# A change to a kernel

A Trainium2 kernel in Tile for eight cores. Each change is traced through the code before it is run; then its result is given, and at the end why.

## The inputs

From the reference program:

~~~python
D_MODEL = 2048
BATCH = 1
SEQ = 256
DEPTH = 2
N_META = 16
ATTN_HEADS = 16
ATTN_HEAD_DIM = 64
ATTN_WIDTH = ATTN_HEADS * ATTN_HEAD_DIM
Q_BLOCK = 128
CONV_WIDTH = D_MODEL - ATTN_WIDTH
CONV_K = 3
PROJ_WIDTH = 3 * ATTN_WIDTH + ATTN_HEADS + 3 * CONV_WIDTH
S5_GROUP = 16
S5_GROUPS = D_MODEL // S5_GROUP
S5_STATE = 64
S5_MIN_DECAY = 1e-4
S5_DT_MIN = 1e-3
S5_DT_MAX = 1e-1
FFN_HIDDEN = int(math.ceil(8 * D_MODEL / 3 / 256) * 256)
NORM_EPS = 1e-6
N_EVEN = (DEPTH + 1) // 2
N_ODD = DEPTH // 2
kernel_name = "fox_shortconv_s5_hybrid_trunk"
~~~

The reference program's inputs, by name, type and shape, before any split over the cores:

~~~text
x: bfloat16 [1, 256, 2048]
meta_tokens: bfloat16 [16, 2048]
norm_g: bfloat16 [2, 4, 2048]
ab_w_in: bfloat16 [1, 2048, 6160]
ab_b_f: bfloat16 [1, 16]
ab_conv_w: bfloat16 [1, 3, 1024]
ab_conv_b: bfloat16 [1, 1024]
ab_w_o: bfloat16 [1, 2048, 2048]
s5_a_re: bfloat16 [1, 128, 64]
s5_a_im: bfloat16 [1, 128, 64]
s5_log_step: bfloat16 [1, 128]
s5_b_re: bfloat16 [1, 128, 64, 16]
s5_b_im: bfloat16 [1, 128, 64, 16]
s5_c_re: bfloat16 [1, 128, 16, 64]
s5_c_im: bfloat16 [1, 128, 16, 64]
s5_d: bfloat16 [1, 2048]
s5_w_glu1: bfloat16 [1, 2048, 2048]
s5_w_glu2: bfloat16 [1, 2048, 2048]
ffn_w_gate: bfloat16 [2, 2048, 5632]
ffn_w_up: bfloat16 [2, 2048, 5632]
ffn_w_down: bfloat16 [2, 5632, 2048]
~~~

## The kernel

This version passes the check below. Parts that the changes do not touch are left out, as marked.

~~~python
import numpy as np
from concourse import mybir, bass
from concourse.masks import make_identity
AF = mybir.ActivationFunctionType
ALU = mybir.AluOpType
AX = mybir.AxisListType
BF = mybir.dt.bfloat16
F32 = mybir.dt.float32
AXES = ("core_a", "core_b", "hbm")
L = 272
LR = 256
NCH = 34
LNEXP = "natural_log_exp_and_others"
EPS = 1e-6
def input_shard_spec():
    ax = AXES
    return {
        "ab_b_f": (None, ax),
        "ab_conv_w": (None, None, ax),
        "ab_conv_b": (None, ax),
        "ab_w_o": (None, None, ax),
        "s5_a_re": (None, ax, None),
# ... lines 23 to 30 left out
        "s5_w_glu2": (None, None, ax),
        "ffn_w_gate": (None, None, ax),
        "ffn_w_up": (None, None, ax),
        "ffn_w_down": (None, None, ax),
    }
def _consts():
    c = np.zeros((128, 266 + 44), np.float32)
    p = np.arange(128)
    c[:, 0:128] = np.where(p[None, :] <= p[:, None], 0.0, -1e30)
    for g in range(8):
        c[:, 128 + g] = (p // 16 == g)
    for a in range(2):
        c[:, 136 + a] = (p // 64 == a)
    c[:, 138:266] = ((p[:, None] % 32) // 16 == p[None, :] // 64)
    for a in range(2):
        c[:, 308 + a] = ((p % 32) // 16 == a)
    c[:, 266:275] = np.arange(9)
    c[:, 275:308] = 8.0 * np.arange(1, 34)
    e = np.zeros((24, 3, 128), np.float32)
    for i in range(3):
        e[i::3, i] = 1.0 / 2048.0
    return c, e
def kernel(tc, ins, outs):
    nc = tc.nc
    V, S, P, T, SY = nc.vector, nc.scalar, nc.gpsimd, nc.tensor, nc.sync
    GROUP = [list(range(8))]
    out = outs[0]
    def tt(eng, o, a, b, op):
        return eng.tensor_tensor(out=o, in0=a, in1=b, op=op)
    def mul(eng, o, a, b):
        return tt(eng, o, a, b, ALU.mult)
    def add(eng, o, a, b):
        return tt(eng, o, a, b, ALU.add)
    def sub(eng, o, a, b):
        return tt(eng, o, a, b, ALU.subtract)
    def ts(eng, o, a, s1, op0, s2=None, op1=None):
        if op1 is None:
            return eng.tensor_scalar(out=o, in0=a, scalar1=s1, scalar2=None, op0=op0)
        return eng.tensor_scalar(out=o, in0=a, scalar1=s1, scalar2=s2, op0=op0, op1=op1)
    def stt(o, a, s, b, op0, op1, **kw):
        return V.scalar_tensor_tensor(out=o, in0=a, scalar=s, in1=b, op0=op0, op1=op1, **kw)
    def act(o, a, f, **kw):
        return S.activation(out=o, in_=a, func=f, **kw)
    import contextlib
    stack = contextlib.ExitStack()
    with stack:
        cp = stack.enter_context(tc.sbuf_pool(name="const", bufs=1))
# ... lines 78 to 81 left out
        def big(tag, name, shape, dt=BF):
            return ap_.tile(shape, dt, name=name, tag="big" + tag, bufs=1)
        def f2(name, shape=None, dt=F32):
            return ap_.tile(shape or [128, 2, L], dt, name=name, tag="f2", bufs=5)
        def f1(name, shape=None, dt=F32):
            return ap_.tile(shape or [128, L], dt, name=name, tag="f1", bufs=13)
        def hb(name, shape=None, dt=BF):
            return ap_.tile(shape or [128, L], dt, name=name, tag="hb", bufs=8)
        def c1(name, shape, dt=F32):
            return ap_.tile(shape, dt, name=name, tag="c1", bufs=6)
        pp = stack.enter_context(tc.psum_pool(name="ps", bufs=1))
        def acc(name, dt=F32):
            return pp.tile([128, 512 if dt == F32 else 1024], dt, name=name, tag="acc", bufs=6)
        def msc(name, dt=F32):
            return pp.tile([128, 512 if dt == F32 else 1024], dt, name=name, tag="ms", bufs=2)
        stack.enter_context(tc.manual_schedule())
        wj = cp.tile([128, 512], BF, name="wj")
        def warm(n, bank=None):
            ps = (bank or msc)("warm")
            for _ in range(n):
                T.matmul(ps[:, :], lhsT=wj[:, 0:128], rhs=wj[:, :], start=True, stop=True)
        V.memset(wj[:], 0.0)
        pid = nc.partition_id()
        chain = []
        after = []
        SYNC = mybir.DependencyInfo(mybir.DependencyClass.Sync, mybir.DependencyReason.DATA)
        def ld(out, in_, w=4):
            i = SY.dma_start(out=out, in_=in_)
            while after:
                tc.add_manual_dep(i.ins, after.pop().ins.name, SYNC, reason="loads after a send")
            if len(chain) >= w:
                tc.add_manual_dep(i.ins, chain[-w].ins.name, SYNC, reason="bounded loads")
            chain.append(i)
        x01 = big("A", "x01", [128, 2, 2048])
        u0 = big("C", "u0", [128, 16, L])
        xj = big("B", "xj", [128, 2, 2048])
        xt = [x01[:, 0, :], x01[:, 1, :]]
        x2g = xj[:, 0, 0:256]
        junk = xj[:, 1, :]
        x = ins["x"][0]
        glt = cp.tile([128, 128], BF, name="glt")
        SY.dma_start(out=xt[0][0:16, :], in_=ins["meta_tokens"][:, :])
        SY.dma_start(out=xt[0][16:128, :], in_=x[0:112, :])
        SY.dma_start(out=glt[:], in_=ins["norm_g"].rearrange("l n (k p) -> (l n k) p", p=128))
        SY.dma_start(out=xt[1][:, :], in_=x[112:240, :])
        SY.dma_start(out=x2g, in_=x[240:256, :].rearrange("t (g f) -> g t f", g=8))
        carr, earr = _consts()
        ctab = nc.inline_tensor(carr)
        etab = nc.inline_tensor(earr)
        cst = cp.tile([128, carr.shape[1]], F32, name="cst")
        selst = cp.tile([24, 3, 128], F32, name="selst")
        maskg = cst[:, 128:136]
        padm = cst[:, 136:138]
        maskw = cst[:, 138:266]
        nvec = cst[:, 266:308]
        mwc = cst[:, 308:310]
        wi = ins["ab_w_in"][0].rearrange("(k p) c -> p k c", p=128)
        wfg = cp.tile([128, 16, 2], BF, name="wfg")
        w8 = [dp.tile([128, 16, 256], BF, name=f"win{i}", offset=8192 * i) for i in range(3)]
        colb = {"q": 0, "k": 1024, "v": 2048, "gc": 3072 + 16 + 1024, "xc": 3072 + 16 + 2048, "gb": 3072 + 16}
        slot = {"q": (0, 0), "k": (0, 1), "v": (1, 0), "gc": (1, 1), "xc": (2, 0), "gb": (2, 1)}
        def load_in(n):
            i, h = slot[n]
            SY.dma_start(out=w8[i][:, :, h * 128:(h + 1) * 128], in_=wi[:, :, bass.ds(pid * 128 + colb[n], 128)])
        SY.dma_start(out=wfg[:], in_=wi[:, :, bass.ds(pid * 2 + 3072, 2)])
        load_in("q")
        bfc = cp.tile([2, 1], BF, name="bfc")
        SY.dma_start(out=bfc[:], in_=ins["ab_b_f"].rearrange("o h -> h o"))
        s5ab = cp.tile([16, 128], BF, name="s5ab")
        SY.dma_start(out=s5ab[0:8, :], in_=ins["s5_a_re"][0].rearrange("(q r) p -> q (r p)", r=2))
        SY.dma_start(out=s5ab[8:16, :], in_=ins["s5_a_im"][0].rearrange("(q r) p -> q (r p)", r=2))
        lsb = cp.tile([128, 8], BF, name="lsb")
        lsv = ins["s5_log_step"].rearrange("o (q r) -> r o q", r=2)
        for r in range(2):
            SY.dma_start(out=lsb[64 * r:64 * r + 64, :], in_=lsv[r].broadcast_to([64, 8]))
        load_in("k")
        SY.dma_start(out=cst[:], in_=ctab[:, :])
        SY.dma_start(out=selst[:], in_=etab[:, :, :])
        load_in("v")
        load_in("gc")
        cwc = cp.tile([128, 4], BF, name="cwc")
        SY.dma_start(out=cwc[:, 0:3], in_=ins["ab_conv_w"][0].rearrange("j c -> c j"))
        SY.dma_start(out=cwc[:, 3:4], in_=ins["ab_conv_b"].rearrange("o c -> c o"))
        load_in("xc")
        xo = ap_.tile([128, 3, 256], BF, name="xo", tag="KB", bufs=1)
        oc = bass.ds(pid * 256, 256)
        wo = big("A", "wo", [128, 16, 256])
        wov = ins["ab_w_o"][0].rearrange("(k p) c -> p k c", p=128)
        bw = cp.tile([128, 2, 8, 16], BF, name="bw")
        cw_in = cp.tile([128, 2, 2, 64], BF, name="cw_in")
        dcol = cp.tile([128, 2], BF, name="dcol")
        g13b = cp.tile([128, 256], BF, name="g13b")
        small = [(xo[0:16, 0], ins["meta_tokens"][:, oc]), (xo[16:128, 0], x[0:112, oc]),
                 (xo[:, 1], x[112:240, oc]), (xo[0:16, 2], x[240:256, oc])]
        for ri, n in enumerate(("s5_b_re", "s5_b_im")):
            bv = ins[n][0].rearrange("(q r) p h -> r p q h", r=2)
            small += [(bw[64 * r:64 * r + 64, ri], bv[r]) for r in range(2)]
        for ri, n in enumerate(("s5_c_re", "s5_c_im")):
            small.append((cw_in[:, ri], ins[n][0].rearrange("(t g) h p -> (g h) t p", t=2)))
        small.append((dcol[:], ins["s5_d"][0].rearrange("(t p) -> p t", p=128)))
        for o_, i_ in small[:4]:
            SY.dma_start(out=o_, in_=i_)
        load_in("gb")
        for o_, i_ in small[4:]:
            SY.dma_start(out=o_, in_=i_)
        for h in range(4):
            ld(out=wo[:, 4 * h:4 * h + 4], in_=wov[:, 4 * h:4 * h + 4])
        class FfnW:
            def __init__(self, l):
                self.l = l
                self.wgu = wp.tile([128, 16, 1408], BF, name=f"wgu{l}", tag="wgu")
                self.gv = ins["ffn_w_gate"][l].rearrange("(k p) c -> p k c", p=128)
                self.uv = ins["ffn_w_up"][l].rearrange("(k p) c -> p k c", p=128)
            def hidden(self, *groups, ks=(0, 4, 8, 12), w=4):
                wgu, gv, uv = self.wgu, self.gv, self.uv
                for c0, c1_ in groups:
                    for k in ks:
                        ld(out=wgu[:, k:k + 4, c0:c1_], in_=gv[:, k:k + 4, c0:c1_], w=w)
                        ce = min(c1_, 640)
                        ld(out=wgu[:, k:k + 4, 768 + c0:768 + ce], in_=uv[:, k:k + 4, c0:ce], w=w)
            def down(self):
                l = self.l
                ld(out=self.wgu[:, :, 704:768], in_=self.uv[:, :, 640:704])
                if l == 1:
                    ld(out=g13b[:], in_=ins["norm_g"][1, 3:4, bass.ds(pid * 256, 256)].broadcast_to([128, 256]))
                wd = self.wd = dp.tile([128, 44, 256], BF, name=f"wd{l}", offset=0)
                dv = ins["ffn_w_down"][l].rearrange("(r c) n -> c r n", r=8)
                for t in range(5):
                    for r in (0, 4):
                        ld(out=wd[:, 8 * t + r:8 * t + r + 4, :], in_=dv[128 * t:128 * t + 128, r:r + 4])
                for r in range(8):
                    ld(out=wd[16 * r:16 * r + 16, 40:44, :],
                       in_=ins["ffn_w_down"][l, 704 * r + 640:704 * r + 704].rearrange("(a p) n -> p a n", a=4), w=8)
        G0, G1, G2 = (0, 256), (256, 512), (512, 704)
        F0 = FfnW(0)
        F0.hidden(G0, ks=(0,), w=2)
        identb = cp.tile([128, 128], BF, name="identb")
        make_identity(nc, identb[:])
        identf = cp.tile([128, 128], F32, name="identf")
        P.tensor_copy(out=identf[:], in_=identb[:])
        onesf = cp.tile([128, 128], F32, name="onesf")
        V.memset(onesf[:], 1.0)
        maskb = cp.tile([128, 128], BF, name="maskb")
        invd = cp.tile([8, 128], F32, name="invd")
        V.memset(invd[:], 1.0 / 2048.0)
        onesb = cp.tile([128, 1], BF, name="onesb")
        V.memset(onesb[:], 1.0)
        e3 = cp.tile([128, 3, 3], BF, name="e3")
# ... lines 230 to 232 left out
        epsc = cp.tile([128, 1], F32, name="epsc")
        V.memset(epsc[:], EPS)
        ones1 = f1("ones1", [2, L])
        V.memset(ones1[:], 1.0)
        hpi = cp.tile([128, 1], F32, name="hpi")
        V.memset(hpi[:], float(np.pi / 2))
        sel = cp.tile([66, 2, 128], BF, name="sel")
        negc3 = hb("negc3", [66, L])
        P.memset(negc3[:], 0.0)
        P.memset(sel[:], 0.0)
        for h in range(2):
            for b in (0, 32, 64):
                P.tensor_copy(out=sel[b:b + 2, h, :], in_=identf[b:b + 2, b + h:b + h + 1].to_broadcast([2, 128]))
        zc = f1("zc", [128, L + 2])
        P.memset(zc[:, 0:2], 0.0)
        S.preload_act_table_set(LNEXP)
        t8 = lambda n: cp.tile([128, 8], F32, name=n)
        MAGIC = 12582912.0
        P1, P2 = 6.28125, 0.0019350051879882812
        P3 = float(2 * np.pi - P1 - P2)
        def s5_a():
            abp = msc("abp", BF)
            T.transpose(abp[:, 0:16], s5ab[:], identb[0:16, 0:16])
            ab = cp.tile([128, 2, 8], F32, name="ab")
            S.copy(out=ab[:].rearrange("p a b -> p (a b)"), in_=abp[:, 0:16])
            lam = t8("lam")
            ts(P, lam[:], ab[:, 0], -1e-4, ALU.min)
            dl = t8("dl")
            act(dl[:], lsb[:], AF.Exp)
            x1, ang = t8("x1"), t8("ang")
            mul(P, x1[:], lam[:], dl[:])
            mul(P, ang[:], ab[:, 1], dl[:])
            kq, rg = t8("kq"), t8("rg")
            ts(P, kq[:], ang[:], float(1.0 / (2 * np.pi)), ALU.mult)
            ts(P, kq[:], kq[:], MAGIC, ALU.add)
            ts(P, kq[:], kq[:], -MAGIC, ALU.add)
            for c in (P1, P2, P3):
                ts(P, rg[:], kq[:], -c, ALU.mult)
                add(P, ang[:], ang[:], rg[:])
            ts(P, ang[:], ang[:], 3.1415925, ALU.min, -3.1415925, ALU.max)
            mn = cp.tile([128, 9, 8], F32, name="mn")
            mul(P, mn[:], nvec[:, 0:9].unsqueeze(2).to_broadcast([128, 9, 8]), x1[:].unsqueeze(1).to_broadcast([128, 9, 8]))
            return ab, lam, x1, ang, mn
        def s5_t(ab, lam, x1, ang, mn):
            at = cp.tile([128, 42, 8], F32, name="at")
            kt = f2("kt", [128, 42, 8])
            mul(P, at[:], nvec.unsqueeze(2).to_broadcast([128, 42, 8]), ang[:].unsqueeze(1).to_broadcast([128, 42, 8]))
            ts(P, kt[:], at[:], float(1.0 / (2 * np.pi)), ALU.mult)
            ts(P, kt[:], kt[:], MAGIC, ALU.add)
            ts(P, kt[:], kt[:], -MAGIC, ALU.add)
            kw = f2("kw", [128, 42, 8])
            for c in (P1, P2, P3):
                ts(P, kw[:], kt[:], -c, ALU.mult)
                add(P, at[:], at[:], kw[:])
            ts(P, at[:], at[:], 3.1415925, ALU.min, -3.1415925, ALU.max)
            return ab, lam, x1, mn, at
        def s5_sin(ab, lam, x1, mn, at):
            tab = cp.tile([128, 2, 42, 8], F32, name="tab")
            sh = t8("sh")
            S.preload_act_table_set("silu_and_others")
            th = t8("th")
            act(th[:], x1[:], AF.Tanh, scale=0.5)
            act(tab[:, 1], at[:], AF.Sin)
            act(sh[:], at[:, 1], AF.Sin, scale=0.5)
            act(at[:], at[:], AF.Abs)
            act(tab[:, 0], at[:], AF.Sin, scale=-1.0, bias=hpi[:])
            S.preload_act_table_set(LNEXP)
            return ab, lam, th, mn, tab, sh
        def s5_small(ab, lam, th, mn, tab, sh):
            pw = cp.tile([128, 2, 9, 8], F32, name="pw")
# ... lines 303 to 306 left out
            em, td = t8("em"), t8("td")
            ts(V, td[:], th[:], -1.0, ALU.mult, 1.0, ALU.add)
            V.reciprocal(out=td[:], in_=td[:])
            stt(em[:], th[:], 2.0, td[:], ALU.mult, ALU.mult)
            stt(cm1[:], sh[:], -2.0, sh[:], ALU.mult, ALU.mult)
            mul(V, nr[:], em[:], tab[:, 0, 1])
            mul(V, den[:], lam[:], lam[:])
# ... lines 314 to 325 left out
            bb = cp.tile([128, 2, 8, 16], F32, name="bb")
            tb = cp.tile([128, 2, 8, 16], F32, name="tb")
            crb = cr[:].unsqueeze(2).to_broadcast([128, 8, 16])
            cib = ci[:].unsqueeze(2).to_broadcast([128, 8, 16])
            mul(V, bb[:, 0], bw[:, 0], crb)
            mul(V, tb[:, 0], bw[:, 1], cib)
# ... lines 332 to 335 left out
            MD = cp.tile([128, 2, 2, 4, 33], F32, name="MD")
            for t in range(2):
                V.tensor_copy(out=MD[:, t], in_=mn[:, 8, 4 * t:4 * t + 4].unsqueeze(1).unsqueeze(3).to_broadcast([128, 2, 4, 33]))
                V.memset(MD[:, t, :, :, 0:1], 0.0)
            RT = tab[:, :, 9:42, :].rearrange("p r c q -> p r q c")
            return bb, pw, RT, MD
        def s5_ct():
            CT = cp.tile([128, 2, 8, 16], F32, name="CT")
            cps = msc("cps", BF)
            for ri in range(2):
                for tt_ in range(2):
                    T.transpose(cps[0:64, (ri * 2 + tt_) * 128:(ri * 2 + tt_ + 1) * 128], cw_in[:, ri, tt_, :], identb[:])
            cpv = cps[0:64, 0:512].rearrange("p (a q r h) -> p a q r h", a=2, q=8, r=2)
            for r in range(2):
                for ri in range(2):
                    S.copy(out=CT[64 * r:64 * r + 64, ri], in_=cpv[:, ri, :, r, :])
            return CT
        ssx = cp.tile([128, 3], F32, name="ssx")
        m16 = cp.tile([128, 16], F32, name="m16")
        V.tensor_reduce(out=m16[:], in_=identf[:].rearrange("p (g t) -> p t g", g=8), axis=AX.X, op=ALU.add)
        for i in range(2):
            act(junk[:], xt[i][:], AF.Square, accum_out=ssx[:, i:i + 1])
        act(junk[:, 0:256], x2g, AF.Square, accum_out=ssx[:, 2:3])
        warm(14)
        G = cp.tile([128, 8, 16], F32, name="G")
        Go = cp.tile([128, 8, 2], F32, name="Go")
        gps = msc("gps", BF)
        T.transpose(gps[:, 0:128], glt[:], identb[:])
        V.tensor_copy(out=G[:].rearrange("p a b -> p (a b)"), in_=gps[:, 0:128])
        xg2 = big("D", "xg2", [128, 16, L])
        r0p = msc("r0p")
        r0b = f1("r0b")
        r0s = f1("r0s")
        for kk in range(0, 16, 4):
            tp = acc("tp", BF)
            tv = tp[:].rearrange("p (j t) -> p j t", j=4)
            for j in range(4):
                for i in range(2):
                    T.transpose(tv[:, j, i * 128:i * 128 + 128], xt[i][:, (kk + j) * 128:(kk + j + 1) * 128], identb[:])
            if kk < 12:
                warm(2)
            else:
                for i, n, dg in dgs:
                    T.matmul(r0p[:, i * 128:i * 128 + n], lhsT=onesf[:], rhs=dg[:, :n], start=True, stop=True)
                lnx = f1("lnx")
                act(lnx[:], r0p[:, 0:L], AF.Ln, scale=1.0 / 2048.0, bias=epsc[:])
                act(r0b[:], lnx[:], AF.Exp, scale=-0.5)
                act(r0s[:], lnx[:], AF.Exp, scale=-1.0)
            for j in range(4):
                ts(V, u0[:, kk + j, 0:256], tv[:, j, :], G[:, 0, kk + j:kk + j + 1], ALU.mult)
            if kk == 8:
                dgs = []
                for i, n, mk in ((0, 128, identf), (1, 128, identf), (2, 16, m16)):
                    dg = f1("dg", [128, 128])
                    ts(V, dg[:, :n], mk[:, :n], ssx[:, i:i + 1], ALU.mult)
                    dgs.append((i, n, dg))
                s5a = s5_a()
                s5t = s5_t(*s5a)
            if kk == 4:
                tx = msc("tx", BF)
                for h in range(2):
                    T.transpose(tx[:, 128 * h:128 * h + 128], x2g[:, 128 * h:128 * h + 128], identb[:])
                for gi, dst in ((0, u0), (2, xg2)):
                    for h in range(2):
                        gv = G[:, gi].rearrange("p (g h) -> p h g", h=2)[:, h].unsqueeze(2).to_broadcast([128, 8, 16])
                        mul(V, dst[:, :, 256:272].rearrange("p (g h) t -> p h g t", h=2)[:, h],
                            tx[:, 128 * h:128 * h + 128].rearrange("p (g t) -> p g t", g=8), gv)
            for j in range(4):
                act(xg2[:, kk + j, 0:256], tv[:, j, :], AF.Copy, scale=G[:, 2, kk + j:kk + j + 1])
        fps = msc("fps")
        for k in range(16):
            T.matmul(fps[:2, 0:L], lhsT=wfg[:, k, :], rhs=u0[:, k, :], start=(k == 0), stop=(k == 15))
        V.tensor_copy(out=maskb[:], in_=cst[:, 0:128])
        V.tensor_copy(out=Go[:], in_=G[:, :, bass.ds(pid * 2, 2)])
        bff = cp.tile([2, 1], F32, name="bff")
        V.tensor_copy(out=bff[:], in_=bfc[:])
        def proj(w, c0, m, name):
            ps = acc(name)
            for k in range(16):
                T.matmul(ps[:m, 0:L], lhsT=w[:, k, c0:c0 + m], rhs=u0[:, k, :], start=(k == 0), stop=(k == 15))
            return ps
        def wsl(n):
            i, h = slot[n]
            return w8[i], h * 128
        qT = hb("qT")
        kT = hb("kT")
        vT = hb("vT")
        zf = f1("zf", [2, L])
        mul(V, zf[:], fps[0:2, 0:L], r0b[0:2, :])
        az = f1("az", [2, L])
        act(az[:], zf[:], AF.Abs, bias=bff[:])
        act(az[:], az[:], AF.Exp, scale=-1.0)
        act(az[:], az[:], AF.Ln, bias=1.0)
        act(s5a[4][:], s5a[4][:], AF.Exp)
        mnz = f1("mnz", [2, L])
        ts(V, mnz[:], zf[:], bff[:], ALU.add, 0.0, ALU.min)
        qps = proj(*wsl("q"), 128, "qps")
        sub(V, mnz[:], az[:], mnz[:])
        negc = f1("negc", [2, L])
        V.tensor_tensor_scan(out=negc[:], data0=ones1[:], data1=mnz[:], initial=0.0, op0=ALU.mult, op1=ALU.add)
        stt(qT[:], qps[:, 0:L], 0.125, r0b[:], ALU.mult, ALU.mult)
        ps = proj(*wsl("k"), 128, "kps")
        mul(V, kT[:], ps[:, 0:L], r0b[:])
        nmid = hb("nmid", [2, L])
        V.tensor_copy(out=negc3[0:2, :], in_=negc[:])
        sub(V, mnz[:], negc[:], negc3[0:2, :])
        V.tensor_copy(out=nmid[:], in_=mnz[:])
        S.copy(out=negc3[32:34, :], in_=nmid[:])
        sub(V, negc3[64:66, :], mnz[:], nmid[:])
        vps = proj(*wsl("v"), 128, "vps")
        mul(V, vT[:], vps[:, 0:L], r0b[:])
        xown = f1("xown", [128, 2, L], BF)
        gg = cp.tile([128, 2, 2], F32, name="gg")
        mul(V, gg[:, 0, :], Go[:, 1, :], Go[:, 2, :])
        gm = cp.tile([128, 2, 2], F32, name="gm")
        V.tensor_copy(out=gm[:, 0, :], in_=Go[:, 1, :])
        ts(V, gm[:, 1, :], Go[:, 5, :], 0.5, ALU.mult)
        mul(V, gg[:, 1, :], gm[:, 1, :], Go[:, 6, :])
        QT = ((0, 128), (128, 128), (256, 16))
        sps = [acc("sps0"), acc("sps1"), acc("sps2a"), acc("sps2b")]
        def sview(qt, hh):
            q0, qn = QT[qt]
            kn = q0 + qn
            return sps[2 + hh][:qn, 0:kn] if qt == 2 else sps[hh][:qn, q0:q0 + kn]
        def qk(qt, hh):
            q0, qn = QT[qt]
            b0 = 64 * hh
            T.matmul(sview(qt, hh), lhsT=qT[b0:b0 + 64, q0:q0 + qn], rhs=kT[b0:b0 + 64, 0:q0 + qn], start=True, stop=False)
        def bias(qt, hh):
            q0, qn = QT[qt]
            sv = sview(qt, hh)
            T.matmul(sv[:, q0:q0 + qn], lhsT=identb[:qn, :qn], rhs=maskb[:qn, :qn], start=False, stop=False)
            T.matmul(sv, lhsT=sel[:, hh, 0:qn], rhs=negc3[:, 0:q0 + qn], start=False, stop=True)
        QORD = (1, 2, 0)
        for qt in QORD[:2]:
            for hh in range(2):
                qk(qt, hh)
        for qt in QORD[:2]:
            for hh in range(2):
                bias(qt, hh)
        for hh in range(2):
            qk(0, hh)
            bias(0, hh)
        vtp = msc("vtp", BF)
        for i, n in ((0, 128), (1, 128), (2, 16)):
            T.transpose(vtp[:n, i * 128:(i + 1) * 128], vT[:, i * 128:i * 128 + n], identb[:])
        gcp = proj(*wsl("gc"), 128, "gcps")
        pes = {}
        for qt in QORD:
            q0, qn = QT[qt]
            kn = q0 + qn
            nm = c1("nm", [128, 2])
            sm = c1("sm", [128, 2])
            pe = ap_.tile([128, 2, L], BF, name=f"pe{qt}", tag="f1", bufs=13)
            for hh in range(2):
                V.tensor_reduce(out=nm[:qn, hh:hh + 1], in_=sview(qt, hh), axis=AX.X, op=ALU.max, negate=True)
            for hh in range(2):
                act(pe[:qn, hh, :kn], sview(qt, hh), AF.Exp, bias=nm[:qn, hh:hh + 1], accum_out=sm[:qn, hh:hh + 1])
            pes[qt] = (pe, sm)
        vtok = ap_.tile([128, 3, 128], BF, name="vtok")
        S.copy(out=vtok[:, 0:2, :].rearrange("p a b -> p (a b)"), in_=vtp[:, 0:256])
        S.copy(out=vtok[0:16, 2, :], in_=vtp[0:16, 256:384])
        for qt in QORD:
            pe, sm = pes[qt]
            qn = QT[qt][1]
            kn = sum(QT[qt])
            V.reciprocal(out=sm[:qn], in_=sm[:qn])
            for hh in range(2):
                ts(V, pe[:qn, hh, :kn], pe[:qn, hh, :kn], sm[:qn, hh:hh + 1], ALU.mult)
        gcs = f1("gcs")
        mul(V, gcs[:], gcp[:, 0:L], r0s[:])
        cwf = cp.tile([128, 4], F32, name="cwf")
        V.tensor_copy(out=cwf[:], in_=cwc[:])
        pT = ap_.tile([128, 2, 3, L], BF, name="pT", tag="GD", bufs=1)
        for qt in QORD:
            q0, qn = QT[qt]
            kn = q0 + qn
            pe = pes[qt][0]
            tps = msc("tps", BF)
            tv = tps[:, 0:2 * (qt + 1) * qn].rearrange("p (h b q) -> p h b q", h=2, b=qt + 1)
            for hh in range(2):
                for kb in range(qt + 1):
                    kbn = min(128, kn - kb * 128)
                    T.transpose(tv[:kbn, hh, kb, :], pe[:qn, hh, kb * 128:kb * 128 + kbn], identb[:qn, :qn])
            nb = min(qt + 1, 2)
            V.tensor_copy(out=pT[:, :, 0:nb, q0:kn], in_=tv[:, :, 0:nb, :])
            if qt == 2:
                V.tensor_copy(out=pT[:16, :, 2, q0:kn], in_=tv[:16, :, 2, :])
        xcp = proj(*wsl("xc"), 128, "xcps")
        oT = hb("oT")
        ops = acc("ops")
        for hh in range(2):
            b0 = 64 * hh
            for kb, (k0, kbn) in enumerate(QT):
                T.matmul(ops[b0:b0 + 64, k0:L], lhsT=vtok[:kbn, kb, b0:b0 + 64], rhs=pT[:kbn, hh, kb, k0:L],
                         start=(kb == 0), stop=(kb == 2), skip_group_check=True)
        s5s = s5_sin(*s5t)
        mul(V, zc[:, 2:], xcp[:, 0:L], gcs[:])
        cv = f1("cv")
        ts(V, cv[:], zc[:, 0:L], cwf[:, 0:1], ALU.mult, cwf[:, 3:4], ALU.add)
        V.tensor_copy(out=oT[:], in_=ops[:, 0:L])
        stt(cv[:], zc[:, 1:L + 1], cwf[:, 1:2], cv[:], ALU.mult, ALU.add)
        stt(cv[:], zc[:, 2:L + 2], cwf[:, 2:3], cv[:], ALU.mult, ALU.add)
        mul(V, cv[:], cv[:], r0b[:])
        ps = proj(*wsl("gb"), 128, "gbps")
        cT = hb("cT")
        mul(V, cT[:], ps[:, 0:L], cv[:])
        agA = ap_.tile([128, 16, L], BF, name="agA")
        agM = ap_.tile([128, 8, 2, L], BF, name="agM")
        agH0 = hp.tile([128, 44, L], BF, name="agH0", offset=0)
        agS = [ap_.tile([24, L], F32, name=f"agS{i}") for i in range(5)]
        agF = ap_.tile([128, 2, 8], F32, name="agF")
        def fl3(a):
            return a.rearrange("p a b c -> p a (b c)")
        r5i = []
        lnl = []
        def rstd_from(ps_ap, n, name, hcopy=None):
            r = f1(name)
            ln = f1("ln")
            lnl[:] = [ln]
            r5i[:] = [act(ln[:, 0:n], ps_ap, AF.Ln, bias=epsc[:])]
            if hcopy is not None:
                act(hcopy[:, 0:n], ln[:, 0:n], AF.Exp, scale=-0.5)
            act(r[:, 0:n], ln[:, 0:n], AF.Exp, scale=-0.5)
            return r
        def colsum(srcs, n, name):
            st = pp.tile([1, 512], F32, name=name, tag="ms", bufs=2)
            for i, s in enumerate(srcs):
                T.matmul(st[0:1, 0:n], lhsT=onesb[:], rhs=s, start=(i == 0), stop=(i == len(srcs) - 1))
            sb = f1("stsb", [1, L])
            S.copy(out=sb[0:1, 0:n], in_=st[0:1, 0:n])
            return sb
        def bcast_sum(ag, n, name):
            ps = pp.tile([128, 512], F32, name=name, tag="ms", bufs=2)
            T.matmul(ps[:, 0:n], lhsT=invd[:], rhs=ag[0:8, 0:n], start=True, stop=True)
            return ps
        def ag_send(cc, dst, src, sem, pat, **sizes):
            return cc.remote_dma_broadcast_einops(dst, src, remote_sem=sem, repeat=pat, sizes=sizes or None)
        def mixer_out(cc, sems, mps, n, base, agm, agsA, gi, base_u, hown, pre, loads, extra=None, mk_mgg=None):
            mgg = f1(pre + "mgg", [128, 2, L], BF)
            mg = f2(pre + "mg")
            msq = f1(pre + "msq", [128, 2, L], BF)
            hf = 0.5 if mk_mgg else 1.0
            for t in range(2):
                if mk_mgg:
                    mk_mgg(t)
                    act(msq[:, t, 0:n], mps[t], AF.Square, scale=hf)
                elif t == 1:
                    act(msq[:, t, 0:n], mps[t], AF.Square)
                ts(V, mgg[:, t, 0:n], mps[t], gg[:, gi, t:t + 1], ALU.mult)
                if t == 0 and not mk_mgg:
                    act(msq[:, t, 0:n], mps[t], AF.Square)
# ... lines 588 to 591 left out
            for t in range(2):
                mgi = act(mg[:, t, 0:n], mps[t], AF.Copy, scale=gm[:, gi, t:t + 1])
            after.append(mgi)
            loads()
            if mk_mgg:
                S.preload_act_table_set(LNEXP)
            warm(8)
            if extra:
                extra()
# ... lines 601 to 607 left out
            for t in range(2):
                mul(P, h1[:, t, 0:n], mg[:, t, 0:n], r1[:, 0:n])
                add(P, h1[:, t, 0:n], h1[:, t, 0:n], hown[:, t])
            u2 = big("C" if gi == 0 else "D", pre + "u2", [128, 16, L])
            u2v = u2[:, :, 0:n].rearrange("p (r t) f -> p r t f", t=2)
            for t, ra, re in ((0, 0, 2), (0, 2, 5), (0, 5, 8), (1, 0, 4), (1, 4, 8)):
                rb = r1h[:, 0:n].unsqueeze(1).to_broadcast([128, re - ra, n])
                mul(V, u2v[:, ra:re, t, :], agm[:, ra:re, t, 0:n], rb)
                add(V, u2v[:, ra:re, t, :], u2v[:, ra:re, t, :], base_u(ra, re, t))
# ... lines 617 to 619 left out
        def s2_send(cc, hsq, n, agsB, sem, pre):
            sb2 = colsum([hsq[:, t, 0:n] for t in range(2)], n, pre + "cs2")
            return ag_send(cc, agsB[0:8, 0:n], sb2[0:1, 0:n], sem, "R p f -> S (R p) f")
        def s2_recv(cc, i3, n, agsB, sem, pre):
            cc.wait_inc(sem, i3, acquire=[agsB[0:8, 0:n]])
            rp2 = bcast_sum(agsB, n, pre + "rp2")
            r2 = rstd_from(rp2[:, 0:n], n, "r2")
            shh = f1(pre + "shh")
            S.copy(out=shh[:, 0:n], in_=rp2[:, 0:n])
            return r2, shh
        KORD = [2 * r + t for t in range(2) for r in range(8)]
        def ffn_hidden(cc, sems, u2, st, n, wgu, agH, pre, extra=None):
            incs = []
            def mm(ps, c0, k):
                T.matmul(ps[:, 0:n], lhsT=wgu[:, k, c0:c0 + 128], rhs=u2[:, k, 0:n], start=(k == 0), stop=(k == 15))
            def finish(t, gp, up, r2):
                if t < 5:
                    m, ga, ua, rr = 128, gp[:, 0:n], up[:, 0:n], r2[:, 0:n]
                else:
                    m, ga, ua, rr = 64, gp[0:64, 0:n], gp[64:128, 0:n], r2[64:128, 0:n]
                g1 = f1("g1")
# ... lines 641 to 646 left out
                if t < 5:
                    dst = agH[:, 8 * t:8 * t + 8, 0:n]
                    incs.append((ag_send(cc, dst, hd[:, 0:n], sems[t], "R p f -> S p R f"), dst))
                else:
                    dst = agH[:, 40:44, 0:n]
                    incs.append((ag_send(cc, dst, hd[:64, 0:n], sems[t], "R (a p) f -> S (R p) a f", a=4), dst))
            warm(6)
            head = [(acc(pre + "g"), acc(pre + "u")) for _ in range(2)]
            hsq, agsB, s2s = st
            for ki, k in enumerate(KORD):
                if ki == 5:
                    i3 = s2_send(cc, hsq, n, agsB, s2s, pre)
# ... lines 659 to 663 left out
            for t in range(2, 6):
                gp = acc(pre + "g")
                up = acc(pre + "u") if t < 5 else None
                for k in KORD:
                    mm(gp, 128 * t, k)
# ... lines 669 to 679 left out
            S.preload_act_table_set(LNEXP)
            for t, (i, d) in enumerate(incs):
                cc.wait_inc(sems[t], i, acquire=[d])
            return r2, shh
        def s5_big(bb, pw, CT, res):
            WT = big("B", "WT", [128, 2, 2, 8, 4, 2, 16])
            GD = ap_.tile([128, 2, 9, 8, 16], BF, name="GD", tag="GD", bufs=1)
            def pwh(r, n, h):
                return pw[:, r, 0:n, 4 * h:4 * h + 4].unsqueeze(3).to_broadcast([128, n, 4, 16])
            def vh(a, r, n, h):
                return a[:, r, 4 * h:4 * h + 4].unsqueeze(1).to_broadcast([128, n, 4, 16])
            E = V
            bbp = cp.tile([128, 2, 8, 32], BF, name="bbp")
            for r in range(2):
                ts(E, bbp[:, :, :, 16 * r:16 * r + 16], bb[:], padm[:, r:r + 1], ALU.mult)
            for src, n, dst in ((bb, 8, WT), (CT, 9, GD)):
                for ri in range(2):
                    for h in range(2):
# ... lines 698 to 701 left out
                        mul(E, tb2[:, 0:n], pwh(1, n, h), vh(src, 1 - ri, n, h))
                        if dst is WT:
                            wa, wb = [a[:, 0:n].rearrange("p n q h -> p (n q) h").unsqueeze(2).to_broadcast([128, 32, 2, 16]) for a in (ta, tb2)]
                            tt(E, WT[:, ri, h].rearrange("p n q r h -> p (n q) r h"), wa, wb, ALU.add if ri else ALU.subtract)
                        elif ri == 0:
                            sub(E, dst[:, ri, :, hs, :], ta[:, 0:n], tb2[:, 0:n])
                        else:
                            stt(fl3(dst[:, ri, :, hs, :]), fl3(ta[:, 0:n]), -1.0, fl3(tb2[:, 0:n]), ALU.mult, ALU.subtract)
                        yield
            CW = big("A", "CW", [128, 2, 8, 8, 32])
# ... lines 712 to 715 left out
            WTT = big("D", "WTT", [128, 2, 2, 8, 128])
# ... lines 717 to 726 left out
            KB = ap_.tile([128, 2, 8, 8, 16], BF, name="KB", tag="KB", bufs=1)
# ... lines 728 to 744 left out
        with tc.collective(replica_groups=GROUP, shared_outs=outsA, sems=5) as cc:
# ... lines 746 to 754 left out
            CT = s5_ct()
# ... lines 756 to 758 left out
            def own_and_tables():
                gens.append(s5_big(bb, pw, CT, s5res))
                step(1)
            def step(n=1):
                for _ in range(n):
                    next(gens[0], None)
# ... lines 765 to 774 left out
            def loads0():
                F0.hidden(G1, G2)
                F0.down()
            def base0(ra, re, t):
                return xg2[:].rearrange("p (r t) f -> p r t f", t=2)[:, ra:re, t, :]
            u2, h1, hsq = mixer_out(cc, sm_[2:5], [mp[t][:, 0:L] for t in range(2)], L, None, agM, agS[0], 0, base0, xown[:], "a", loads0,
                                    own_and_tables)
        with tc.collective(replica_groups=GROUP, shared_outs=[agH0[:], agS[1][:], agS[2][:]], sems=8) as cc:
# ... lines 783 to 797 left out
            CW, WTT, KB = s5res
# ... lines 799 to 805 left out
            st3 = pp.tile([3, 512], F32, name="st3", tag="ms", bufs=2)
# ... lines 807 to 822 left out
            for n in ("s5_w_glu1", "s5_w_glu2"):
                glu.append(hp.tile([128, 16, 256], BF, name=n, offset=8192 * len(glu)))
# ... lines 825 to 877 left out
        for t, E in ((0, V), (1, P)):
# ... lines 879 to 927 left out
        def mgg1(t):
            stt(m1[:, t, :], sgs[t][:], 1.0, zp[0][t][:, 0:LR], ALU.add, ALU.mult)
        def base1(ra, re, t):
            return agR[:, ra:re, t, :]
# ... lines 932 to 934 left out
        agH1 = hp.tile([128, 44, LR], BF, name="agH1", offset=0)
        with tc.collective(replica_groups=GROUP, shared_outs=[agH1[:], agS[4][:], agR[:]], sems=8) as cc:
# ... lines 937 to 940 left out
            ih = []
            def h3_tokens(n_):
                calls.append(n_)
                if len(calls) == 2:
                    V.tensor_copy(out=h3b[:], in_=h3[:, :, 0:LR])
                if len(calls) == 3:
                    h3p = msc("h3p", BF)
                    for tt_ in range(2):
                        for t in range(2):
                            T.transpose(h3p[:, tt_ * 256 + t * 128: tt_ * 256 + (t + 1) * 128], h3b[:, t, tt_ * 128:(tt_ + 1) * 128], identb[:])
                    S.copy(out=h3t[:].rearrange("p a b -> p (a b)"), in_=h3p[:, 0:512])
                    ih.append(ag_send(cc, agR[:], h3t[:], sm_[7], "R p t f -> S p R t f"))
# ... lines 953 to 963 left out
        with tc.collective(replica_groups=GROUP, shared_outs=[agA[:], agM[:], agF[:]], sems=4) as cc:
            sm_ = cc.sems
            ssf = cp.tile([128, 2], F32, name="ssf")
            rsF = cp.tile([128, 2], F32, name="rsF")
# ... lines 968 to 975 left out
            j8 = cp.tile([128, 2, 8], F32, name="j8")
            def rstd(t):
                rt = rsF[:, t:t + 1]
                cc.wait_inc(sm_[t], i1[t], acquire=[agF[:, t, :]])
                act(j8[:, t], agF[:, t, :], AF.Copy, accum_out=rt)
                act(rt, rt, AF.Ln, scale=1.0 / 2048.0, bias=epsc[:])
                act(rt, rt, AF.Exp, scale=-0.5)
                cc.wait_inc(sm_[2 + t], io[t], acquire=[agO[t]])
            def scaled(t, a):
                act(ofin[:, t, a:a + 2], agO[t][:, a:a + 2], AF.Copy, scale=rsF[:, t:t + 1])
            def full(t):
                stt(ofin[:, t, 0:4], agO[t][:, 0:4], rsF[:, t:t + 1], agR[:, 0:4, t, :], ALU.mult, ALU.add)
                SY.dma_start(out=out[0, 128 * t:128 * t + 128, 0:1024], in_=ofin[:, t, 0:4].rearrange("p r f -> p (r f)"))
            def plus(E, t, a):
                add(E, ofin[:, t, a:a + 2], ofin[:, t, a:a + 2], agR[:, a:a + 2, t, :])
            def store(t):
                SY.dma_start(out=out[0, 128 * t:128 * t + 128, 1024:2048], in_=ofin[:, t, 4:8].rearrange("p r f -> p (r f)"))
# ... lines 993 to 1007 left out
~~~

## The check

Each version is built for the chip and then run in the instruction-level simulator with its race detector on. The run must end, and the outputs must be finite and agree with the reference within bounds. A version can fail by a data race, a semaphore race, a deadlock, NaN or inf, wrong values, a read of memory that it has not written, or a refusal by the build. The simulator fills memory that was never written with NaN and refuses most reads of bytes that still belong to an earlier tile. Tile gives a tile its slot at its first write; tiles of one tag take their slots in the order in which the code first writes them, while other ready work may be reordered; a deadlock over slots is found when the kernel is built.

## Change 1, to the kernel above

~~~diff
--- before.py
+++ after.py
@@ -43,9 +43,9 @@
         c[:, 136 + a] = (p // 64 == a)
     c[:, 138:266] = ((p[:, None] % 32) // 16 == p[None, :] // 64)
     for a in range(2):
-        c[:, 308 + a] = ((p % 32) // 16 == a)
-    c[:, 266:275] = np.arange(9)
-    c[:, 275:308] = 8.0 * np.arange(1, 34)
+        c[:, 266 + a] = ((p % 32) // 16 == a)
+    c[:, 268:277] = np.arange(9)
+    c[:, 277:310] = 8.0 * np.arange(1, 34)
     e = np.zeros((24, 3, 128), np.float32)
     for i in range(3):
         e[i::3, i] = 1.0 / 2048.0
@@ -133,8 +133,8 @@
         maskg = cst[:, 128:136]
         padm = cst[:, 136:138]
         maskw = cst[:, 138:266]
-        nvec = cst[:, 266:308]
-        mwc = cst[:, 308:310]
+        nvec = cst[:, 268:310]
+        mwc = cst[:, 266:268]
         wi = ins["ab_w_in"][0].rearrange("(k p) c -> p k c", p=128)
         wfg = cp.tile([128, 16, 2], BF, name="wfg")
         w8 = [dp.tile([128, 16, 256], BF, name=f"win{i}", offset=8192 * i) for i in range(3)]
@@ -143,10 +143,6 @@
         def load_in(n):
             i, h = slot[n]
             SY.dma_start(out=w8[i][:, :, h * 128:(h + 1) * 128], in_=wi[:, :, bass.ds(pid * 128 + colb[n], 128)])
-        SY.dma_start(out=wfg[:], in_=wi[:, :, bass.ds(pid * 2 + 3072, 2)])
-        load_in("q")
-        bfc = cp.tile([2, 1], BF, name="bfc")
-        SY.dma_start(out=bfc[:], in_=ins["ab_b_f"].rearrange("o h -> h o"))
         s5ab = cp.tile([16, 128], BF, name="s5ab")
         SY.dma_start(out=s5ab[0:8, :], in_=ins["s5_a_re"][0].rearrange("(q r) p -> q (r p)", r=2))
         SY.dma_start(out=s5ab[8:16, :], in_=ins["s5_a_im"][0].rearrange("(q r) p -> q (r p)", r=2))
@@ -154,11 +150,16 @@
         lsv = ins["s5_log_step"].rearrange("o (q r) -> r o q", r=2)
         for r in range(2):
             SY.dma_start(out=lsb[64 * r:64 * r + 64, :], in_=lsv[r].broadcast_to([64, 8]))
+        SY.dma_start(out=nvec, in_=ctab[:, 268:310])
+        SY.dma_start(out=wfg[:], in_=wi[:, :, bass.ds(pid * 2 + 3072, 2)])
+        load_in("q")
+        bfc = cp.tile([2, 1], BF, name="bfc")
+        SY.dma_start(out=bfc[:], in_=ins["ab_b_f"].rearrange("o h -> h o"))
         load_in("k")
-        SY.dma_start(out=cst[:], in_=ctab[:, :])
-        SY.dma_start(out=selst[:], in_=etab[:, :, :])
+        SY.dma_start(out=cst[:, 0:268], in_=ctab[:, 0:268])
         load_in("v")
         load_in("gc")
+        SY.dma_start(out=selst[:], in_=etab[:, :, :])
         cwc = cp.tile([128, 4], BF, name="cwc")
         SY.dma_start(out=cwc[:, 0:3], in_=ins["ab_conv_w"][0].rearrange("j c -> c j"))
         SY.dma_start(out=cwc[:, 3:4], in_=ins["ab_conv_b"].rearrange("o c -> c o"))
@@ -366,46 +367,62 @@
         r0p = msc("r0p")
         r0b = f1("r0b")
         r0s = f1("r0s")
-        for kk in range(0, 16, 4):
+        tvs = []
+        def x_tiles(kk):
             tp = acc("tp", BF)
             tv = tp[:].rearrange("p (j t) -> p j t", j=4)
             for j in range(4):
                 for i in range(2):
                     T.transpose(tv[:, j, i * 128:i * 128 + 128], xt[i][:, (kk + j) * 128:(kk + j + 1) * 128], identb[:])
-            if kk < 12:
-                warm(2)
-            else:
+            tvs.append(tv)
+        def to_u0(E, kk):
+            for j in range(4):
+                if E is V:
+                    ts(V, u0[:, kk + j, 0:256], tvs[kk // 4][:, j, :], G[:, 0, kk + j:kk + j + 1], ALU.mult)
+                else:
+                    act(u0[:, kk + j, 0:256], tvs[kk // 4][:, j, :], AF.Copy, scale=G[:, 0, kk + j:kk + j + 1])
+        def to_xg2(E, kk, js=range(4)):
+            for j in js:
+                if E is V:
+                    ts(V, xg2[:, kk + j, 0:256], tvs[kk // 4][:, j, :], G[:, 2, kk + j:kk + j + 1], ALU.mult)
+                else:
+                    act(xg2[:, kk + j, 0:256], tvs[kk // 4][:, j, :], AF.Copy, scale=G[:, 2, kk + j:kk + j + 1])
+        def last_rows(gi, dst):
+            for h in range(2):
+                gv = G[:, gi].rearrange("p (g h) -> p h g", h=2)[:, h].unsqueeze(2).to_broadcast([128, 8, 16])
+                mul(V, dst[:, :, 256:272].rearrange("p (g h) t -> p h g t", h=2)[:, h],
+                    tx[:, 128 * h:128 * h + 128].rearrange("p (g t) -> p g t", g=8), gv)
+        x_tiles(0)
+        tx = msc("tx", BF)
+        for h in range(2):
+            T.transpose(tx[:, 128 * h:128 * h + 128], x2g[:, 128 * h:128 * h + 128], identb[:])
+        for kk in (4, 8, 12):
+            x_tiles(kk)
+        warm(2)
+        to_u0(V, 0)
+        last_rows(0, u0)
+        to_u0(V, 4)
+        dgs = []
+        for i, n, mk in ((0, 128, identf), (1, 128, identf), (2, 16, m16)):
+            dg = f1("dg", [128, 128])
+            ts(V, dg[:, :n], mk[:, :n], ssx[:, i:i + 1], ALU.mult)
+            dgs.append((i, n, dg))
+        to_u0(V, 8)
+        to_u0(S, 12)
+        last_rows(2, xg2)
+        s5a = s5_a()
+        s5t = s5_t(*s5a)
+        fps = msc("fps")
+        for n_, k in enumerate((0, 1, 2, 3, 4, 5, 6, 7, 12, 13, 14, 15, 8, 9, 10, 11)):
+            if n_ == 4:
                 for i, n, dg in dgs:
                     T.matmul(r0p[:, i * 128:i * 128 + n], lhsT=onesf[:], rhs=dg[:, :n], start=True, stop=True)
-                lnx = f1("lnx")
-                act(lnx[:], r0p[:, 0:L], AF.Ln, scale=1.0 / 2048.0, bias=epsc[:])
-                act(r0b[:], lnx[:], AF.Exp, scale=-0.5)
-                act(r0s[:], lnx[:], AF.Exp, scale=-1.0)
-            for j in range(4):
-                ts(V, u0[:, kk + j, 0:256], tv[:, j, :], G[:, 0, kk + j:kk + j + 1], ALU.mult)
-            if kk == 8:
-                dgs = []
-                for i, n, mk in ((0, 128, identf), (1, 128, identf), (2, 16, m16)):
-                    dg = f1("dg", [128, 128])
-                    ts(V, dg[:, :n], mk[:, :n], ssx[:, i:i + 1], ALU.mult)
-                    dgs.append((i, n, dg))
-                s5a = s5_a()
-                s5t = s5_t(*s5a)
-            if kk == 4:
-                tx = msc("tx", BF)
-                for h in range(2):
-                    T.transpose(tx[:, 128 * h:128 * h + 128], x2g[:, 128 * h:128 * h + 128], identb[:])
-                for gi, dst in ((0, u0), (2, xg2)):
-                    for h in range(2):
-                        gv = G[:, gi].rearrange("p (g h) -> p h g", h=2)[:, h].unsqueeze(2).to_broadcast([128, 8, 16])
-                        mul(V, dst[:, :, 256:272].rearrange("p (g h) t -> p h g t", h=2)[:, h],
-                            tx[:, 128 * h:128 * h + 128].rearrange("p (g t) -> p g t", g=8), gv)
-            for j in range(4):
-                act(xg2[:, kk + j, 0:256], tv[:, j, :], AF.Copy, scale=G[:, 2, kk + j:kk + j + 1])
-        fps = msc("fps")
-        for k in range(16):
-            T.matmul(fps[:2, 0:L], lhsT=wfg[:, k, :], rhs=u0[:, k, :], start=(k == 0), stop=(k == 15))
-        V.tensor_copy(out=maskb[:], in_=cst[:, 0:128])
+            T.matmul(fps[:2, 0:L], lhsT=wfg[:, k, :], rhs=u0[:, k, :], start=(n_ == 0), stop=(n_ == 15))
+        lnx = f1("lnx")
+        act(lnx[:], r0p[:, 0:L], AF.Ln, scale=1.0 / 2048.0, bias=epsc[:])
+        act(r0b[:], lnx[:], AF.Exp, scale=-0.5)
+        act(r0s[:], lnx[:], AF.Exp, scale=-1.0)
+        to_xg2(S, 0, (0, 1))
         V.tensor_copy(out=Go[:], in_=G[:, :, bass.ds(pid * 2, 2)])
         bff = cp.tile([2, 1], F32, name="bff")
         V.tensor_copy(out=bff[:], in_=bfc[:])
@@ -429,6 +446,10 @@
         act(s5a[4][:], s5a[4][:], AF.Exp)
         mnz = f1("mnz", [2, L])
         ts(V, mnz[:], zf[:], bff[:], ALU.add, 0.0, ALU.min)
+        to_xg2(S, 0, (2, 3))
+        to_xg2(S, 4)
+        to_xg2(V, 8)
+        to_xg2(V, 12)
         qps = proj(*wsl("q"), 128, "qps")
         sub(V, mnz[:], az[:], mnz[:])
         negc = f1("negc", [2, L])
@@ -442,8 +463,7 @@
         V.tensor_copy(out=nmid[:], in_=mnz[:])
         S.copy(out=negc3[32:34, :], in_=nmid[:])
         sub(V, negc3[64:66, :], mnz[:], nmid[:])
-        vps = proj(*wsl("v"), 128, "vps")
-        mul(V, vT[:], vps[:, 0:L], r0b[:])
+        V.tensor_copy(out=maskb[:], in_=cst[:, 0:128])
         xown = f1("xown", [128, 2, L], BF)
         gg = cp.tile([128, 2, 2], F32, name="gg")
         mul(V, gg[:, 0, :], Go[:, 1, :], Go[:, 2, :])
@@ -476,9 +496,7 @@
         for hh in range(2):
             qk(0, hh)
             bias(0, hh)
-        vtp = msc("vtp", BF)
-        for i, n in ((0, 128), (1, 128), (2, 16)):
-            T.transpose(vtp[:n, i * 128:(i + 1) * 128], vT[:, i * 128:i * 128 + n], identb[:])
+        vps = proj(*wsl("v"), 128, "vps")
         gcp = proj(*wsl("gc"), 128, "gcps")
         pes = {}
         for qt in QORD:
@@ -492,6 +510,10 @@
             for hh in range(2):
                 act(pe[:qn, hh, :kn], sview(qt, hh), AF.Exp, bias=nm[:qn, hh:hh + 1], accum_out=sm[:qn, hh:hh + 1])
             pes[qt] = (pe, sm)
+        mul(V, vT[:], vps[:, 0:L], r0b[:])
+        vtp = msc("vtp", BF)
+        for i, n in ((0, 128), (1, 128), (2, 16)):
+            T.transpose(vtp[:n, i * 128:(i + 1) * 128], vT[:, i * 128:i * 128 + n], identb[:])
         vtok = ap_.tile([128, 3, 128], BF, name="vtok")
         S.copy(out=vtok[:, 0:2, :].rearrange("p a b -> p (a b)"), in_=vtp[:, 0:256])
         S.copy(out=vtok[0:16, 2, :], in_=vtp[0:16, 256:384])
~~~

### Trace

1. Hunks in order:
   - `_consts`: the two mask columns move to 266:268, `arange(9)` to 268:277, and the 33 multiples of eight to 277:310.
   - Views: `nvec` becomes 268:310 and `mwc` becomes 266:268.
   - Loads: the S5 loads go ahead of `wfg`, `q` and `bfc`; `cst` is loaded in two pieces; `selst` follows `gc`.
   - Front loop: split into `x_tiles`, `to_u0`, `to_xg2` and `last_rows`. It touches `acc` (6 slots), `ms` (2 slots), `u0`, `xg2`, `dg`, `fps` and `r0p`.
   - `to_xg2` pieces are placed before the `q` projection.
   - `maskb` copy moves after the `negc3` writes.
   - `vps` moves after the score matmuls; `vT` and `vtp` move after the exponentials.

2. Constant columns. Is every column written and loaded once? The width is 266+44 = 310. `maskw` ends at 266, two mask columns fill 266:268, nine values fill 268:277, and 33 fill 277:310. `nvec` is 42 wide: entries 0:9 give 0..8 and 9:42 give 8..264, the same content as before, and `tab[:, :, 9:42, :]` still indexes it properly. The DMAs cover 268:310 and 0:268, which join exactly. All named views move with the table. Closed by `nvec = cst[:, 268:310]`.

3. Load order. `s5_a` reads `s5ab`, `lsb` and `nvec`; `fps` reads `wfg`; `bff` reads `bfc`; `maskb` reads `cst[:, 0:128]`. All these loads are written earlier in the code than their readers, so each reader has a producer for Tile to wait on. `selst` stays among the loads. Both `cst` pieces write disjoint columns of one tile. No byte loses its writer.

4. Python names. `tvs` is appended for kk = 0, 4, 8, 12, so `tvs[kk // 4]` gives indices 0, 1, 2, 3. `last_rows` reads `tx`, bound before the first call. `E` is a parameter, so the later loop variable `E` does not interfere. `dgs` is filled before the `n_ == 4` trip. `s5a[4]` is still `mn`. Closed.

5. Coverage of `u0` and `xg2`. `u0` columns 0:256 come from V for k 0..11 and from S for 12..15; 256:272 come from `last_rows(0, u0)`. All precede the `fps` loop. `xg2` columns 0:256 come from S for k = 0,1, then 2,3, then 4..7, and from V for 8..15; 256:272 come from `last_rows(2, xg2)`. All 16 rows are complete before `base0`. The scale operand `G[:, 0, k]` is an fp32 [128,1] column, legal as an ACTIVATE scale.

6. `ms` slots, with two buffers. First writes run: `warm`, `gps`, `tx`, `warm`, `abp`, `fps`, `r0p`, later `vtp`.
   - `tx` follows the first `warm`; the second `warm` follows `gps`, freed by the copy into `G`.
   - `abp` and `fps` take the places of the second `warm` and `tx`. The readers of `tx` end at `last_rows(2, xg2)`, on V, before `s5_a`. V needs only transposes already issued on PE ahead of these waits.
   - Could `r0p`, first written while `fps` is open, find no slot? `abp` is freed by `S.copy(out=ab...)`. That copy waits for the `abp` transpose, which PE issues before `fps`, and sits behind `to_u0(S, 12)`, whose transposes are earlier still. So `r0p` gets its slot.
   - `zf` needs `fps` and `r0b`, so both banks are held together, exactly two; nothing else of the tag is first written between.

7. Accumulation. Trip 0 of `fps` uses k=0 with start; trip 4 first runs the three `r0p` matmuls, then k=4; trip 8 uses k=12; trip 15 uses k=11 with stop. Each of the 16 indices occurs once. Does `start=True` on `r0p` in mid-group spoil `fps`? By the Trainium skill's PSUM page, such a matmul clears written-bits only in its own 2 KiB bank; `r0p` is another live tile, in another bank. Inside `r0p`, the three starts clear bits, not data, and the column ranges 0:128, 128:256 and 256:272 are disjoint. The values survive.

8. `acc` slots, with six buffers. The four `tp` tiles now live until `to_xg2`, then `qps` is fifth and `kps` sixth. `sps0`, `sps1`, `sps2a`, `sps2b` need four released slots. The `tp` readers on S are `to_xg2(S, 0, ...)` and `to_xg2(S, 4)`, and on V `to_xg2(V, 8)` and `to_xg2(V, 12)`. S reaches them after Abs, Exp and Ln of `az` plus the Exp of `mn`; those rest on `fps`, `r0p` and P work, not on scores. V reaches them after `mnz`, and waits there only on existing `tp` data. The cycle question closes negative.

9. After the scores: `qps` and `kps` are freed by `qT` and `kT`, since the scores need those anyway. `vps` and `gcp` then make six live with the four score banks. V runs all six max reductions, then `mul(V, vT[:], ...)`, which needs only `vps`. PE runs `gcp` before the `vtp` transposes that need `vT`. `xcp` is the next tile; `vps` or a score bank read by the exponentials is free by then. No wait points back.

10. Engine overlap on PSUM. `tvs[3]` is read by S for `u0` and by V for `xg2`; `tvs[0]` and `tvs[1]` by V and then S. The Trainium skill says that two engines reading one bank and quadrant collide. These accesses are to the same tile, under Tile, which serializes same-bank pairs of two engines within a tensor. `tx` has V as its only reader.

11. Moved readers. `maskb` is first read in `bias`, after its new position. `vT` is read by the `vtp` transposes just after it is written, and `vtok` copies follow. Its `hb` first write still comes after `nmid` and before `oT`. The `f1` first writes remain `dg` three times, `lnx`, `r0b`, `r0s`, `zf`, so that rotation is unchanged. `vtp` takes an `ms` slot after `fps` and `r0p` are read; `tps` can then rotate because S copies `vtok` after the exponentials. No tile is added, so no space sum changes.

12. Parts of `s5_small` and `s5_big` are left out and supply no evidence here; the printed `mwc`, `maskw` and `padm` views are consistent. No fault was found. The riskiest new access is the first write of `r0p` inside the open `fps` group with only two `ms` slots; `S.copy(out=ab[:]...)` frees the needed slot without depending on later PE work. The forecast is a pass, with leftover risk in the longer-held `acc` banks.

Verdict before the run: it passes the check (chance of passing: 89 in 100).

### Result

The version passed the check.

## Why change 1 passed

A near version produced NaN or inf:

~~~text
concourse.bass_interp.WorkerFailure: Worker process crashed during simulation: 1 (exit code 1), 2 (exit code 1), 3 (exit code 1), 4 (exit code 1), 5 (exit code 1), 6 (exit code 1), 7 (exit code 1), 8 (exit code 1)
Worker 1 raised bass_rust.NonfiniteError: vtp_525 has 32768 nan elements, 100%
(The other workers' errors are in this exception's `raised`, and on stderr.)
~~~

From that version to this one:

~~~diff
--- before.py
+++ after.py
@@ -499,7 +499,4 @@
         vps = proj(*wsl("v"), 128, "vps")
         gcp = proj(*wsl("gc"), 128, "gcps")
-        vtp = msc("vtp", BF)
-        for i, n in ((0, 128), (1, 128), (2, 16)):
-            T.transpose(vtp[:n, i * 128:(i + 1) * 128], vT[:, i * 128:i * 128 + n], identb[:])
         pes = {}
         for qt in QORD:
@@ -515,4 +512,7 @@
             pes[qt] = (pe, sm)
         mul(V, vT[:], vps[:, 0:L], r0b[:])
+        vtp = msc("vtp", BF)
+        for i, n in ((0, 128), (1, 128), (2, 16)):
+            T.transpose(vtp[:n, i * 128:(i + 1) * 128], vT[:, i * 128:i * 128 + n], identb[:])
         vtok = ap_.tile([128, 3, 128], BF, name="vtok")
         S.copy(out=vtok[:, 0:2, :].rearrange("p a b -> p (a b)"), in_=vtp[:, 0:256])
~~~

The moved `vT` path is the easiest place to break. Both its producer and its readers left their old places. Now `mul(V, vT[:], vps[:, 0:L], r0b[:])` stands after the `pes` loop, directly before `vtp = msc("vtp", BF)` and the three transposes that read `vT`, so each transpose depends on the write.

The near version had the same multiply after the `pes` loop, but its transposes stood before that loop. In code order they read `vT` before any line had written it. Tile takes dependences from the order of accesses in the code, so the later multiply could not feed them; they read never-written memory, which the checker fills with NaN. The message, `vtp_525 has 32768 nan elements, 100%`, fits 128 × 256 elements, likely the read by `in_=vtp[:, 0:256]`, though the message names no reader. The rule comes from the stated check and the order of the code.

The other risks close too. The `maskw`, `mwc` and `nvec` columns join at 266 and 268 and end at 310. The two `ms` slots suffice, because `abp` is freed by `S.copy(out=ab[:]...)` before `r0p` needs a slot. The sixteen `fps` steps cover every `k` once, and `r0p` is another tile in its own bank.

On a chip. No chip run of this version is shown, and a pass in the simulator leaves that open.

The trace in hindsight. The forecast was right. Step 11 decided it: "`vT` is read by the `vtp` transposes just after it is written". That is the order the near version lacked; step 12 ranked `r0p` as riskier instead.

Step 8 is false twice. "The `tp` readers on S are `to_xg2(S, 0, ...)` and `to_xg2(S, 4)`" leaves out `to_u0(S, 12)`, which reads the fourth `tp` tile on S; its V list likewise leaves out `to_u0(V, 0)`, `to_u0(V, 4)` and `to_u0(V, 8)`. "S reaches them after Abs, Exp and Ln of `az`" fails for `to_xg2(S, 0, (0, 1))`, which stands before `zf` is written. All these readers come earlier on their engines, so the slot conclusion stands. Step 9 says that `mul(V, vT[:], ...)` "needs only `vps`", but it also reads `r0b`, which is written long before. Step 6 says that "V needs only transposes", but the `dg` lines before `last_rows(2, xg2)` also read `ssx`, which S writes earlier without waiting for PE. Neither slip changes a conclusion.

The pass settles the doubts over `acc` and `ms` slots, since a deadlock over slots is found when the kernel is built. Step 12 mentions the omitted parts but rests nothing on them.

To carry over. When a producer is moved later in a Tile kernel, check that every reader of its tile still follows it in the code, since an earlier-placed read gets no dependence on it and can read unwritten memory.
